# A change to a kernel

A Trainium2 kernel in raw Bass for eight cores. Each change is traced through the code before it is run; then its result is given, and at the end why.

## The inputs

From the reference program:

~~~python
D_MODEL = 1024
BATCH = 16
SEQ = 256
DEPTH = 1
DEC_BATCH = 2
DEC_SEQ = 1024
GRID_W = 64
D_CONV = D_MODEL
CONV_W = 3
DN_HEADS = 8
DN_HEAD_DIM = 128
D_DN = DN_HEADS * DN_HEAD_DIM
DN_CONV_W = 3
CHUNK = 64
D_FF = 2816
N_ADA = 9
N_IN = 3 * D_CONV + 4 * D_DN + 2 * D_MODEL + 4 * DN_HEADS
EPS = 1e-6
POS_BASE = 10000.0
def setup_inputs(seed: int = 0) -> dict:
    key = jax.random.key(seed)
    ks = jax.random.split(key, 32)
    f32 = jnp.float32
    L = DEPTH
    def nrm(k, shape, scale):
        return jax.random.normal(k, shape, f32) * scale
    dt = jnp.exp(jax.random.uniform(ks[18], (L, 2, DN_HEADS), f32, np.log(1e-3), np.log(1e-1)))
    return {
        'x_prompt': nrm(ks[0], (BATCH, SEQ, D_MODEL), 1.0),
        'x_sample': nrm(ks[1], (DEC_BATCH, DEC_SEQ, D_MODEL), 1.0),
        'state_dn_fwd': nrm(ks[2], (DEC_BATCH, L, DN_HEADS, DN_HEAD_DIM, DN_HEAD_DIM), 0.05),
        'state_dn_bwd': nrm(ks[3], (DEC_BATCH, L, DN_HEADS, DN_HEAD_DIM, DN_HEAD_DIM), 0.05),
        'c': nrm(ks[4], (DEC_BATCH, D_MODEL), 1.0),
        'c_ctx': nrm(ks[5], (D_MODEL,), 1.0),
        'ada_w': nrm(ks[6], (L, D_MODEL, N_ADA * D_MODEL), 0.5 * D_MODEL ** -0.5),
        'ada_b': nrm(ks[7], (L, N_ADA * D_MODEL), 0.02),
        'norm_ffn1': 1.0 + nrm(ks[8], (L, D_MODEL), 0.02),
        'ffn1_w_gate': nrm(ks[9], (L, D_MODEL, D_FF), D_MODEL ** -0.5),
        'ffn1_w_up': nrm(ks[10], (L, D_MODEL, D_FF), D_MODEL ** -0.5),
        'ffn1_w_down': nrm(ks[11], (L, D_FF, D_MODEL), D_FF ** -0.5),
        'norm_mix': 1.0 + nrm(ks[12], (L, D_MODEL), 0.02),
        'w_in': nrm(ks[13], (L, D_MODEL, N_IN), D_MODEL ** -0.5),
        'conv_w': nrm(ks[14], (L, CONV_W, D_CONV), CONV_W ** -0.5),
        'conv_out_w': nrm(ks[15], (L, D_CONV, D_MODEL), D_CONV ** -0.5),
        'dn_conv_w': nrm(ks[16], (L, DN_CONV_W, 3 * D_DN), DN_CONV_W ** -0.5),
        'dn_a_log': jnp.log(jax.random.uniform(ks[17], (L, 2, DN_HEADS), f32, 1.0, 16.0)),
        'dn_dt_bias': dt + jnp.log(-jnp.expm1(-dt)),
        'dn_norm_w': 1.0 + nrm(ks[19], (L, DN_HEAD_DIM), 0.02),
        'dn_out_w': nrm(ks[20], (L, D_DN, D_MODEL), D_DN ** -0.5),
        'w_o': nrm(ks[21], (L, D_MODEL, D_MODEL), D_MODEL ** -0.5),
        'norm_ffn2': 1.0 + nrm(ks[22], (L, D_MODEL), 0.02),
        'ffn2_w_gate': nrm(ks[23], (L, D_MODEL, D_FF), D_MODEL ** -0.5),
        'ffn2_w_up': nrm(ks[24], (L, D_MODEL, D_FF), D_MODEL ** -0.5),
        'ffn2_w_down': nrm(ks[25], (L, D_FF, D_MODEL), D_FF ** -0.5),
        'norm_f': 1.0 + nrm(ks[26], (D_MODEL,), 0.02),
    }
~~~

## The kernel

This version passes the check below. Parts that the changes do not touch are left out, as marked.

~~~python
import math
import numpy as np
from contextlib import ExitStack
import concourse.bass as bass
import concourse.mybir as mybir
from concourse.bass_utils import run_bass_kernel_spmd
F32 = mybir.dt.float32
BF16 = mybir.dt.bfloat16
AF = mybir.ActivationFunctionType
ALU = mybir.AluOpType
T = 1024
D = 1024
# ... lines 13 to 26 left out
    def up(self, key, by=1):
        self.n += by
        self.table[key] = self.n
        return self.sem, by
    def at(self, key):
        return self.sem, (self.table[key] if self.final else self.table.get(key, 1))
# ... lines 33 to 35 left out
    def wait_ge(self, sem, value):
        if self.past.get(sem.name, 0) < value:
            self.past[sem.name] = value
            self.e.wait_ge(sem, value)
def build_nc(final):
# ... lines 41 to 66 left out
    with ExitStack() as es:
# ... lines 68 to 85 left out
        scrb = [sb(f"scrb{i}", [128, T], BF16) for i in range(2)]
# ... lines 87 to 97 left out
        onesb = cb[:, 128:256]
# ... lines 99 to 103 left out
        def bank(i):
            return pst[i // 2][:, (i % 2) * 512:(i % 2) * 512 + 512]
# ... lines 106 to 188 left out
        sqb = [scrb[0][:], scrb[1][:], flat(ktok), zs]
# ... lines 190 to 225 left out
        ho_mm, ho_act, ho_dve = sig("out_norm_mm"), sig("out_norm_act"), sig("og")
# ... lines 227 to 280 left out
        def _(e):
# ... lines 282 to 292 left out
            def norm_sum(k, j):
                q.wait_ge(*nsq.at((k, j, 1)))
                for half in range(2):
                    i = e.matmul(bank(6 + half), lhsT=onesb, rhs=scrb[j % 2][:, half * 512:(half + 1) * 512], start=(j == 0), stop=(j == NT - 1))
                i.then_inc(*nmm.up((k, j)))
            def norm_last(k):
                for half in range(2):
                    q.wait_ge(*nsq.at((k, NT - 1, half)))
                    e.matmul(bank(6 + half), lhsT=onesb, rhs=scrb[(NT - 1) % 2][:, half * 512:(half + 1) * 512], start=False, stop=True).then_inc(*nmm.up((k, NT - 1, half)))
# ... lines 302 to 337 left out
            def half_sum(k, m):
                half, j = m // 8, m % 8
                q.wait_ge(*nsq.at((k, j, half)))
                e.matmul(bank(6 + half), lhsT=onesb, rhs=scrb[j % 2][:, half * 512:(half + 1) * 512], start=(j == 0), stop=(j == 7)).then_inc(*nmm.up((k, j, half)))
# ... lines 342 to 383 left out
            def square_sum(i):
                q.wait_ge(*pa_act.at((i, "sq")))
                q.wait_ge(*row_dve.at("rp"))
                for t in range(8):
                    col = (i // 8) * 64 + t * 8 + i % 8
                    m_ = e.matmul(bank(6)[:, col:col + 1], lhsT=sqb[i % 4][:, t * 128:(t + 1) * 128], rhs=onesb[:, 0:1], start=True, stop=True)
# ... lines 390 to 462 left out
                    q.wait_ge(*loaded(("ada", 10 + h)))
                    r = slot(("ada", 10 + h))
                    for t_ in range(4):
                        for c in range(8):
                            m_ = e.matmul(b[:, t_:t_ + 1], lhsT=r[:, c * 512 + t_ * 128:c * 512 + (t_ + 1) * 128], rhs=scb[:, c:c + 1], start=(c == 0), stop=(c == 7))
                else:
                    chunk, part = {"C": (("cxab", h), 0), "X": (("cxab", h), 1), "A": (("cxab", h), 2), "B": (("cxab", h), 3),
                                   "Z": (("zg", h - 1), 0), "G": (("zg", h - 1), 1)}[name[0]]
                    q.wait_ge(*loaded(chunk))
                    r = slot(chunk)
                    cols = half_of(name)[0]
                    for c in range(8):
                        m_ = e.matmul(b, lhsT=r[:, part * 1024 + c * 128:part * 1024 + (c + 1) * 128], rhs=uT[:, c, cols], start=(c == 0), stop=(c == 7))
                m_.then_inc(*f_mm.up(key))
            def kk(h, g):
                if g == 0:
                    q.wait_ge(*(w_act.at(h - 1) if h > 0 else pa_dve.at((22, "r"))))
                else:
                    q.wait_ge(*ya_dve.at((h, 1, 0, "a")))
                for p in range(4):
                    t = 4 * g + p
                    i = e.matmul(pst[0][:, p * 256:(p + 1) * 256], lhsT=kq[h][:, t, 0, :], rhs=kq[h][:, t, :, :].rearrange("p m n -> p (m n)"), start=True, stop=True)
                i.then_inc(*kk_mm.up((h, g)))
            def exponent(h, g, a):
                for d in range(2):
                    if a == "y":
                        if g == 0:
                            q.wait_ge(*(w_dve.at(h - 1) if h > 0 else pa_dve.at((23, "r"))))
                            q.wait_ge(*sel_done.at((h, 1)))
                        else:
                            q.wait_ge(*dx_act.at((h, d, 0, "a")))
                    else:
                        q.wait_ge(*dx_act.at((h, d, g, "y")))
                    ps = bank(2 + d)
                    f = fr[1 if a == "y" else 0]
                    e.matmul(ps, lhsT=sel[0:48, d, 0, :], rhs=f[0:48, g * 512:(g + 1) * 512], start=True, stop=False)
                    for p in range(4):
                        t = 4 * g + p
                        e.matmul(ps[:, p * 128:(p + 1) * 128], lhsT=f[:, t * 128:(t + 1) * 128], rhs=sel[:, d, 1, :], start=False, stop=False)
                    e.matmul(ps.rearrange("p (q n) -> p q n", q=4), lhsT=identb, rhs=over((neg_y if a == "y" else neg_a)[d], 4), start=False, stop=True).then_inc(*dx_mm.up((h, d, g, a)))
            def merge_m(h, lv):
                for d in range(2):
                    if lv == 0:
                        q.wait_ge(*ya_dve.at((h, d, 1, "yh")))
                        q.wait_ge(*ya_dve.at((h, 1, 1, "a")))
                        q.wait_ge(*dx_act.at((h, 1, 1, "a")))
                    elif lv == 1:
                        q.wait_ge(*m_dve.at((h, d, 0)))
                    else:
                        q.wait_ge(*r_act.at((h, d, lv - 1)))
                    for t in range(8):
                        if lv == 0:
                            i = e.matmul(pst[d][:, t * 128:(t + 1) * 128], lhsT=Yh[d][:, t, :], rhs=identb, start=True, stop=True)
                        else:
                            i = e.matmul(bank(2 * d + lv % 2)[:, t * 64:(t + 1) * 64], lhsT=Yh[d][:, t, :], rhs=blocks1(Rm[d], t, MERGE[lv], d), start=True, stop=True)
                    i.then_inc(*m_mm.up((h, d, lv)))
            def merge_r(h, lv):
                b = MERGE[lv]
                if lv < 6:
                    for d in range(2):
                        q.wait_ge(*m_dve.at((h, d, lv)))
                        if lv > 1:
                            q.wait_ge(*rt_act.at((h, d, lv - 1)))
                        for t in range(8):
                            i = e.matmul(bank(2 * d + 1 - lv % 2)[:, t * 64:(t + 1) * 64], lhsT=RT[d][:, t, :], rhs=blocks1(Mh[d], t, b, d), start=True, stop=True)
                        i.then_inc(*r_mm.up((h, d, lv)))
                for d in range(2):
                    q.wait_ge(*m_dve.at((h, d, lv)))
                    q.wait_ge(*aside.at((h, d, lv)))
                    if lv == 6:
                        q.wait_ge(*rt_act.at((h, d, 5)))
# ... lines 534 to 539 stand in the diff
                    q.wait_ge(*vt_act.at(h))
                    for t in range(8):
# ... lines 542 to 547 stand in the diff
                    for t in range(8):
                        i = e.matmul(pst[d][:, t * 128:(t + 1) * 128], lhsT=BEK[d][:, t, :], rhs=RT[d][:, t, :], start=True, stop=True)
                    i.then_inc(*w_mm.up((h, d)))
            def state(h, d, n):
                return s0h[h % 2][:, d, :] if n == 0 else Sbf[(n - 1) % 2][:, d, :]
            def scan_v(h, n):
                if n == 0:
                    q.wait_ge(*w_act.at(h))
                    q.wait_ge(*w_dve.at(h))
                    q.wait_ge(*tk_dve.at((h, 1, "kd")))
                    q.wait_ge(*ld_s0[h % 2].at(h))
                    if h > 0:
                        q.wait_ge(*s_new.at((h - 1, 7)))
                        q.wait_ge(*ho_dve.at((h - 1, "n")))
                    else:
                        q.wait_ge(*vt_act.at(7))
                        q.wait_ge(*row_act.at("fr1"))
                else:
                    q.wait_ge(*s_new.at((h, 1, n - 1) if n % 2 else (h, n - 1)))
                for d in range(2):
                    i = e.matmul(bank(7)[:, d * 128:(d + 1) * 128], lhsT=wT[d][:, (n, 7 - n)[d], :], rhs=state(h, d, n), start=True, stop=True)
                i.then_inc(*sc_v.up((h, n)))
            def scan_os(h, n):
                b = h % 2
                q.wait_ge(*vn_done.at((h, n)))
                for d in range(2):
                    i = e.matmul(bank(7)[:, 256 + d * 128:384 + d * 128], lhsT=kd[b][d][:, (n, 7 - n)[d], :], rhs=vnew[:, d, :], start=True, stop=True)
                i.then_inc(*sc_s.up((h, n)))
                if n > 0:
                    q.wait_ge(*(o_act if n <= 4 else o_dve).at((h, n - 1)))
                elif h > 0:
                    q.wait_ge(*o_dve.at((h - 1, 7)))
                for d in range(2):
                    t = (n, 7 - n)[d]
                    c = 128 * (d if n < 4 else 1 - d)
# ... lines 583 to 593 stand in the diff
                for g in range(2):
                    kk(h, g)
                    exponent(h, g, "y")
                    if h > 0:
                        scan_v(h - 1, g)
                    fill(h, ("X0", "X1")[g])
                    exponent(h, g, "a")
                    if h > 0:
                        scan_os(h - 1, g)
                    if g == 0:
                        fill(h, "C1")
                    else:
# ... lines 606 to 630 stand in the diff
                q.wait_ge(*loaded(("dn_out", j // 4)))
                q.wait_ge(*(ya.at(n - 5) if n < 13 else mi_b.at(n - 13)))
                for half in range(2):
                    for c in heads:
                        q.wait_ge(*ho_dve.at((c, "og")))
                        i = e.matmul(t4(ps[:, half * 512:(half + 1) * 512]), lhsT=r[:, c * 512 + c0:c * 512 + c0 + 128], rhs=kq[c][:, half * 4:half * 4 + 4, 0, :],
                                     start=(c == 0), stop=(c == 7))
                if heads[-1] == 7:
                    i.then_inc(*yb_mm.up(j))
            def tail(n):
                if n < 3:
                    q.wait_ge(*(f_dve.at((7, "B1")), w_act.at(7), w_dve.at(7))[n])
                elif n < 5:
                    q.wait_ge(*tl_act.at(n - 3))
                else:
                    q.wait_ge(*ya.at(n - 5))
                ps = tail_pair(n)
                j = (n - 2) % 8
                c0 = (j % 4) * 128
                if n < 2:
                    q.wait_ge(*loaded(("zg", 7)))
                    r = slot(("zg", 7))
                    dense(ps, lambda c: r[:, n * 1024 + c * 128:n * 1024 + (c + 1) * 128], ucol, 8).then_inc(*tl_mm.up(n))
                else:
                    q.wait_ge(*loaded(("conv_out", j // 4)))
                    r = slot(("conv_out", j // 4))
                    dense(ps, lambda c: r[:, c * 512 + c0:c * 512 + c0 + 128], lambda c: zc[:, c, :], 8).then_inc(*ya_mm.up(j))
            tail(0)
            for n in range(8):
                scan_v(7, n)
                tail(n + 1)
                scan_os(7, n)
            tail(9)
            out_norm(7)
            for part in (range(7), range(7, 8)):
                for n in range(10, 13):
                    dn_out(n, part)
            for n in range(13, 18):
                dn_out(n, range(8))
            for m in range(16):
                half, j = m // 8, m % 8
                c0 = (j % 4) * 128
                q.wait_ge(*loaded(("w_o", j // 4)))
                r = slot(("w_o", j // 4))
                q.wait_ge(*(mi_b.at(5 + m // 2) if m < 6 else xup.at((1, (m - 6) % 8, (m - 6) // 8))))
                for c in range(8):
                    q.wait_ge(*mi_a.at(c))
                    i = e.matmul(wo_bank(m), lhsT=r[:, c * 512 + c0:c * 512 + c0 + 128], rhs=mi[:, c, half * 512:(half + 1) * 512], start=(c == 0), stop=(c == 7))
                i.then_inc(*wo_mm.up((j, half)))
                half_sums(2, m)
            half_sum(2, 14)
            half_sum(2, 15)
            gate_up(1, 0, NFT)
            down(1, 2)
        @block.scalar
        def _(e):
            q = Lane(e)
            def square(k, j, half):
                c = slice(half * 512, half * 512 + 512)
                q.wait_ge(*(x_pos.at(j) if k == 0 else xup.at((k - 1, j, half))))
                if j >= 2:
                    q.wait_ge(*nmm.at((k, j - 2) if k == 0 else (k, j - 2, half)))
                e.activation(out=scrb[j % 2][:, c], in_=xT[:, j, c], func=AF.Square).then_inc(*nsq.up((k, j, half)))
            def rstd_of(k, half):
                c = slice(half * 512, half * 512 + 512)
                q.wait_ge(*nmm.at((k, NT - 1, half)))
                q.wait_ge(*const.at(1))
                e.activation(out=rstd[:, c], in_=bank(6 + half), func=AF.Ln, scale=1.0 / D, bias=epsc[:, 0:1]).then_inc(*rln.up((k, half)))
                q.wait_ge(*rln.at((k, half)))
                e.activation(out=rstd[:, c], in_=rstd[:, c], func=AF.Exp, scale=-0.5).then_inc(*rs.up((k, half)))
            def apply(k, j, half):
# ... lines 702 to 728 left out
            def gate(l):
                for half in range(2):
                    c = slice(half * 512, half * 512 + 512)
                    for ft in range(3):
# ... lines 733 to 735 left out
                        e.activation(out=scrb[ft % 2][:, c], in_=first_bank(2 * ft), func=AF.Silu).then_inc(*sg.up((l, ft) if half else (l, ft, 0)))
                for ft in range(3, NFT):
                    q.wait_ge(*g_mm.at((l, ft)))
                    q.wait_ge(*hm.at((l, ft - 2)))
                    e.activation(out=scrb[ft % 2][:], in_=gu_pair(2 * ft)[:], func=AF.Silu).then_inc(*sg.up((l, ft)))
# ... lines 741 to 763 left out
            def qkv_silu(i):
                q.wait_ge(*pa_dve.at((i, "conv")))
                if i < 16:
# ... lines 767 to 771 left out
                    e.activation(out=tiles8(sqb[i % 4]), in_=dst, func=AF.Square).then_inc(*pa_act.up((i, "sq")))
# ... lines 773 to 828 left out
                    elif h >= 2:
                        q.wait_ge(*sc_o.at((h - 2, 7)))
                    e.activation(out=qd[h % 2][d][:, tt, :], in_=t4(b), func=AF.Exp).then_inc(*f_act.up(key))
                elif name[0] == "Z":
                    if h > 1:
                        q.wait_ge(*ho_dve.at((h - 2, "og")))
                    e.activation(out=zs[:, cols], in_=b, func=AF.Silu).then_inc(*f_act.up(key))
                elif name[0] == "A":
                    q.wait_ge(*kk_mm.at((h, 1)))
                    q.wait_ge(*gc_dve.at((h, 1)))
                    e.activation(out=kq[h][:, tt, 1, :], in_=t4(b), func=AF.Sigmoid).then_inc(*f_act.up(key))
                else:
                    q.wait_ge(*us_mm.at((h - 1, 1)))
                    e.activation(out=vtok[h - 1][:, tt, :], in_=t4(b), func=AF.Sigmoid).then_inc(*f_act.up(key))
            def conv_mid(h):
                q.wait_ge(*f_dve.at((h, "X1")))
                if h > 0:
                    q.wait_ge(*f_dve.at((h - 1, "B1")))
                else:
                    q.wait_ge(*pa_act.at((23, "silu")))
                e.activation(out=scr[1][:], in_=scr[0][:], func=AF.Identity, scale=PT[:, 120 + h:121 + h]).then_inc(*cv_act.up((h, "mid")))
            def exponent(h, g, a):
                for d in range(2):
                    q.wait_ge(*dx_mm.at((h, d, g, a)))
                    if a == "a":
                        q.wait_ge(*ya_dve.at((h, d, g, "y")))
                    elif g == 1:
                        q.wait_ge(*ya_dve.at((h, d, 0, "a")))
                    elif h > 0:
                        q.wait_ge(*ya_dve.at((h - 1, d, 1, "a")))
                    e.activation(out=Dx[d], in_=bank(2 + d), func=AF.Exp).then_inc(*dx_act.up((h, d, g, a)))
            def merge_r(h, lv):
                b = MERGE[lv]
                if lv < 6:
                    for d in range(2):
                        q.wait_ge(*r_mm.at((h, d, lv)))
                        e.activation(out=blocks(Rm[d], b, d), in_=bank(2 * d + 1 - lv % 2).rearrange("p (t n b) -> p t n b", t=8, b=b), func=AF.Identity).then_inc(*r_act.up((h, d, lv)))
                for d in range(2):
                    q.wait_ge(*rt_mm.at((h, d, lv)))
                    e.activation(out=blocks(RT[d], b, 1 - d), in_=bank(2 * d + lv % 2).rearrange("p (t n b) -> p t n b", t=8, b=b), func=AF.Identity).then_inc(*rt_act.up((h, d, lv)))
            def u_out(h):
                q.wait_ge(*us_mm.at((h, 1)))
                if h > 0:
                    q.wait_ge(*vn_done.at((h - 1, 7)))
                e.activation(out=uv[:, 8:16, :], in_=t8(pst[1]), func=AF.Identity).then_inc(*u_act.up(h))
            def w_out(h):
                q.wait_ge(*w_mm.at((h, 0)))
                if h > 0:
                    q.wait_ge(*sc_v.at((h - 1, 7)))
                e.activation(out=flat(wT[0]), in_=pst[0][:], func=AF.Identity).then_inc(*w_act.up(h))
            def scan(h, n):
                if n < 4:
                    q.wait_ge(*sc_o.at((h, n)))
                    if h > 0:
                        q.wait_ge(*ho_dve.at((h - 1, "n")))
                    e.activation(out=pair_of(oacc, n), in_=bank(6)[:, 0:256].rearrange("p (t n) -> p t n", t=2), func=AF.Identity).then_inc(*o_act.up((h, n)))
            def out_sq(h):
                q.wait_ge(*o_dve.at((h, 7)))
                e.activation(out=scrb[1][:], in_=oacc[:], func=AF.Square).then_inc(*ho_act.up((h, "sq")))
            def out_rs(h):
                ps = pst[3]
                q.wait_ge(*ho_mm.at(h))
                e.activation(out=ps[:], in_=ps[:], func=AF.Ln, scale=1.0 / 128, bias=epsc[:, 0:1]).then_inc(*ho_act.up((h, "ln")))
                q.wait_ge(*ho_act.at((h, "ln")))
                e.activation(out=ps[:], in_=ps[:], func=AF.Exp, scale=-0.5).then_inc(*ho_act.up((h, "rs")))
            for h in range(H):
                fill(h, "T")
                for g in range(2):
                    exponent(h, g, "y")
                    exponent(h, g, "a")
                    if h > 0:
                        scan(h - 1, g)
                fill(h, "H0")
                fill(h, "H1")
                for lv in range(1, 7):
# ... lines 904 to 923 stand in the diff
                    q.wait_ge(*tl_mm.at(0))
                    q.wait_ge(*ho_dve.at((6, "og")))
                    e.activation(out=zs, in_=tail_pair(0)[:], func=AF.Silu).then_inc(*tl_act.up(0))
                elif n == 1:
                    q.wait_ge(*tl_mm.at(1))
                    e.activation(out=flat(vtok[7]), in_=tail_pair(1)[:], func=AF.Sigmoid).then_inc(*tl_act.up(1))
            out_sq(7)
            out_rs(7)
            norm(2)
            gate(1)
            q.wait_ge(*hm.at((1, NFT - 1)))
            norm(3)
        @block.vector
        def _(e):
            q = Lane(e)
            def derive_scale(k, normcol):
                e.scalar_tensor_tensor(out=modx[:, k * 8:k * 8 + 8], in0=mod[:, (3 * k + 1) * 8:(3 * k + 2) * 8], scalar=1.0,
                                       in1=PT[:, normcol:normcol + 8], op0=ALU.add, op1=ALU.mult).then_inc(*modx_done.up((k, 0)))
            def derive_gate(k, gscale):
                e.tensor_scalar(out=modx[:, 24 + k * 8:32 + k * 8], in0=mod[:, (3 * k + 2) * 8:(3 * k + 3) * 8], scalar1=gscale, scalar2=None,
                                op0=ALU.mult).then_inc(*modx_done.up((k, 1)))
                q.wait_ge(*modx_done.at((k, 1)))
            def ada(g0, g1):
                q.wait_ge(*ada_mm.at(g1 - 1))
                e.tensor_tensor(out=mod[:, g0 * 4:g1 * 4], in0=bank(7)[:, g0 * 4:g1 * 4], in1=PT[:, g0 * 4:g1 * 4], op=ALU.add).then_inc(*mod_done.up(g0))
                q.wait_ge(*mod_done.at(g0))
            def x_update(k, j, half):
                c, m = slice(half * 512, half * 512 + 512), half * 8 + j
                if k == 1:
                    q.wait_ge(*ld_x[j].at(1))
                    q.wait_ge(*wo_mm.at((j, half)))
                    ps = wo_bank(m)
                else:
                    q.wait_ge(*dn_mm.at((k // 2, j, half)))
                    ps = down_bank(k // 2, m)
                e.scalar_tensor_tensor(out=xT[:, j, c], in0=ps, scalar=modx[:, 24 + k * 8 + j:25 + k * 8 + j], in1=xT[:, j, c],
                                       op0=ALU.mult, op1=ALU.add).then_inc(*xup.up((k, j, half)))
            def normed(k, j, half):
                c = slice(half * 512, half * 512 + 512)
                q.wait_ge(*rs.at((k, half)))
                if k < 3:
                    if j >= 2:
                        q.wait_ge(*u_done.at((k, j - 2, half)))
                    e.scalar_tensor_tensor(out=scr[j % 2][:, c], in0=xT[:, j, c], scalar=modx[:, k * 8 + j:k * 8 + j + 1], in1=rstd[:, c],
                                           op0=ALU.mult, op1=ALU.mult).then_inc(*na.up((k, j, half)))
                else:
                    e.scalar_tensor_tensor(out=xT[:, j, c], in0=xT[:, j, c], scalar=PT[:, 96 + j:97 + j], in1=rstd[:, c], op0=ALU.mult, op1=ALU.mult).then_inc(*yt_done.up((j, half)))
            def update_and_norm(k):
                for j in range(NT):
                    x_update(k, j, 0)
                x_update(k, 0, 1)
                x_update(k, 1, 1)
                for j in range(NT):
                    normed(k + 1, j, 0)
                    if j % 2:
                        x_update(k, 2 + j // 2, 1)
                x_update(k, 6, 1)
                x_update(k, 7, 1)
                for j in range(NT):
                    normed(k + 1, j, 1)
            def up(l, f0, f1):
                if f0 == 0:
                    for half in range(2):
                        c = slice(half * 512, half * 512 + 512)
                        for ft in range(3):
                            key = (l, ft) if half else (l, ft, 0)
                            q.wait_ge(*sg.at(key))
                            q.wait_ge(*u_mm.at(key))
                            e.tensor_tensor(out=hT[:, ft, c], in0=scrb[ft % 2][:, c], in1=first_bank(2 * ft + 1), op=ALU.mult).then_inc(*hm.up(key))
                for ft in range(max(3, f0), f1):
                    q.wait_ge(*sg.at((l, ft)))
                    q.wait_ge(*u_mm.at((l, ft)))
                    e.tensor_tensor(out=hT[:, ft, :], in0=scrb[ft % 2][:], in1=gu_pair(2 * ft + 1)[:], op=ALU.mult).then_inc(*hm.up((l, ft)))
# ... lines 997 to 1150 left out
            def w_out(h):
                q.wait_ge(*w_mm.at((h, 1)))
                e.tensor_copy(out=flat(wT[1]), in_=pst[1][:]).then_inc(*w_dve.up(h))
            def scan_v(h, n):
                q.wait_ge(*sc_v.at((h, n)))
                e.tensor_tensor(out=vnew, in0=uv[:, n:16 - n:15 - 2 * n, :], in1=bank(7)[:, 0:256].rearrange("p (d n) -> p d n", d=2), op=ALU.subtract).then_inc(*vn_done.up((h, n)))
            def scan_os(h, n):
                q.wait_ge(*sc_s.at((h, n)))
                for d in range(2):
                    t = (n, 7 - n)[d]
                    cur = s0h[h % 2][:, d, :] if n == 0 else Sbf[(n - 1) % 2][:, d, :]
                    nxt = Sbf[n % 2][:, d, :]
                    gl = glc[:, t, d * 8 + h:d * 8 + h + 1]
                    ps = bank(7)[:, 256 + d * 128:384 + d * 128]
                    if n % 2 == 0:
                        e.scalar_tensor_tensor(out=nxt, in0=cur, scalar=gl, in1=ps, op0=ALU.mult, op1=ALU.add).then_inc(*s_new.up((h, d, n)))
                    else:
                        k = h * 4 + n // 2
                        if k > 0:
                            q.wait_ge(*st_state[d].at(k - 1))
                        e.scalar_tensor_tensor(out=So32[:, d, :], in0=cur, scalar=gl, in1=ps, op0=ALU.mult, op1=ALU.add).then_inc(*s_out.up((d, k)))
                if n % 2 == 1:
                    q.wait_ge(*s_out.at((1, h * 4 + n // 2)))
                    e.tensor_scalar(out=Sbf[n % 2], in0=So32, scalar1=cl[:, 5:6], scalar2=None, op0=ALU.mult).then_inc(*s_new.up((h, n)))
                if n >= 4:
                    q.wait_ge(*sc_o.at((h, n)))
                    if n == 4:
                        q.wait_ge(*o_act.at((h, 3)))
                    acc = pair_of(oacc, n)
                    e.tensor_tensor(out=acc, in0=acc, in1=bank(6)[:, 0:256].rearrange("p (t n) -> p t n", t=2), op=ALU.add).then_inc(*o_dve.up((h, n)))
            def out_norm(h):
                q.wait_ge(*ho_act.at((h, "rs")))
                e.scalar_tensor_tensor(out=oacc[:], in0=oacc[:], scalar=cl[:, 0:1], in1=pst[3][:], op0=ALU.mult, op1=ALU.mult).then_inc(*ho_dve.up((h, "n")))
                q.wait_ge(*ho_dve.at((h, "n")))
                q.wait_ge(*(f_act.at((h + 1, "Z1")) if h < 7 else tl_act.at(0)))
                e.tensor_tensor(out=kq[h][:, :, 0, :], in0=tiles8(oacc[:]), in1=tiles8(zs), op=ALU.mult).then_inc(*ho_dve.up((h, "og")))
            for i in range(24):
                qkv_taps(i)
                if i == 1:
                    q.wait_ge(*row_mm.at("rp"))
                    e.tensor_copy(out=RP, in_=bank(6)[:, 0:256].rearrange("p (t i) -> p t i", t=8)).then_inc(*row_dve.up("rp"))
                    q.wait_ge(*row_dve.at("rp"))
                    e.tensor_tensor(out=W0, in0=RP[:, :, 16:32], in1=cl[:, 16:32].unsqueeze(1).to_broadcast([128, 8, 16]), op=ALU.add).then_inc(*row_dve.up("dt"))
                elif i == 5:
                    q.wait_ge(*row_act.at("sp"))
                    e.scalar_tensor_tensor(out=G, in0=W0, scalar=-1.0, in1=AL.unsqueeze(1).to_broadcast([128, 8, 16]), op0=ALU.mult, op1=ALU.mult).then_inc(*row_dve.up("g"))
                    beta = colsT[:, 2, :].rearrange("p (t i) -> p t i", t=8)
                    e.tensor_scalar(out=BM, in0=beta, scalar1=1e-37, scalar2=None, op0=ALU.max).then_inc(*row_dve.up("bm"))
                elif i == 9:
                    q.wait_ge(*row_mm.at("cum"))
                    e.tensor_copy(out=GC, in_=bank(7)[:, 256:384].rearrange("p (t i) -> p t i", t=8)).then_inc(*row_dve.up("gc"))
                    q.wait_ge(*row_dve.at("gc"))
                    e.tensor_tensor(out=TG, in0=bank(7)[:, 384:512].rearrange("p (t i) -> p t i", t=8), in1=GC, op=ALU.subtract).then_inc(*row_dve.up("tg"))
                elif i == 20:
                    q.wait_ge(*row_act.at(("lq", 1)))
                    q.wait_ge(*row_dve.at("tg"))
                    e.scalar_tensor_tensor(out=Q4[:, :, 0, :], in0=LQ, scalar=-0.5, in1=GC, op0=ALU.mult, op1=ALU.add)
                    e.scalar_tensor_tensor(out=Q4[:, :, 2, :], in0=LK, scalar=-0.5, in1=GC, op0=ALU.mult, op1=ALU.add).then_inc(*row_dve.up("fy"))
                    e.scalar_tensor_tensor(out=LK, in0=LK, scalar=-0.5, in1=LB, op0=ALU.mult, op1=ALU.add).then_inc(*row_dve.up("lkb"))
                    q.wait_ge(*row_dve.at("lkb"))
                    e.tensor_tensor(out=KE, in0=LK, in1=TG, op=ALU.add)
                    e.tensor_tensor(out=Q4[:, :, 1, :], in0=LK, in1=GC, op=ALU.subtract)
                    e.tensor_tensor(out=Q4[:, :, 3, :], in0=LK, in1=GC, op=ALU.subtract).then_inc(*row_dve.up("py"))
                    q.wait_ge(*row_dve.at("py"))
                    e.tensor_copy(out=fsv[:, :, :, 0, :], in_=Q4).then_inc(*row_dve.up("hi"))
                    q.wait_ge(*row_dve.at("hi"))
                    e.tensor_tensor(out=T1, in0=Q4, in1=fsv[:, :, :, 0, :], op=ALU.subtract).then_inc(*row_dve.up("rest"))
                    q.wait_ge(*row_dve.at("rest"))
                    e.tensor_copy(out=fsv[:, :, :, 1, :], in_=T1).then_inc(*row_dve.up("mid"))
                    q.wait_ge(*row_dve.at("mid"))
                    e.tensor_tensor(out=T1, in0=T1, in1=fsv[:, :, :, 1, :], op=ALU.subtract).then_inc(*row_dve.up("rest2"))
                    q.wait_ge(*row_dve.at("rest2"))
                    e.tensor_copy(out=fsv[:, :, :, 2, :], in_=T1).then_inc(*row_dve.up("lo"))
            selector(0)
            q.wait_ge(*row_act.at("ke"))
            q.wait_ge(*st_x.at(7))
            for h in range(H):
                for g in range(2):
                    if g:
                        fill(h, "C1")
                    y_and_a(h, g, "y")
                    if h > 0:
                        scan_v(h - 1, g)
                    if not g:
                        fill(h, "C0")
                    fill(h, ("X0", "X1")[g])
                    y_and_a(h, g, "a")
                    y_hat(h, g)
# ... lines 1239 to 1248 stand in the diff
                        conv_taps(h, taps_left)
                    elif lv == 4:
                        conv_taps(h, taps_right)
                    elif lv == 5:
                        fill(h, "D")
# ... lines 1254 to 1261 stand in the diff
                fill(h, "B0")
                u_out(h)
                fill(h, "B1")
                w_out(h)
                for d in range(2):
                    k_decayed(h, d)
                if h > 0:
                    out_norm(h - 1)
            q.wait_ge(*f_dve.at((7, "D")))
            derive_gate(1, 1.0)
            derive_scale(2, 88)
            derive_gate(2, 0.5)
            def mix_a(j):
                q.wait_ge(*ya_mm.at(j))
                e.tensor_tensor(out=tiles8(mi[:, j, :]), in0=kq[j][:, :, 1, :], in1=t8(tail_pair(2 + j)), op=ALU.mult).then_inc(*ya.up(j))
            for n in range(8):
                scan_v(7, n)
                scan_os(7, n)
                if n >= 1:
                    mix_a(n - 1)
            mix_a(7)
            out_norm(7)
            for j in range(NT):
                q.wait_ge(*yb_mm.at(j))
                if j >= 2:
                    q.wait_ge(*mi_a.at(j - 2))
                e.tensor_tensor(out=scr[j % 2][:], in0=flat(vtok[j]), in1=tail_pair(10 + j)[:], op=ALU.mult).then_inc(*mi_b.up(j))
                q.wait_ge(*mi_b.at(j))
                e.tensor_tensor(out=mi[:, j, :], in0=mi[:, j, :], in1=scr[j % 2][:], op=ALU.add).then_inc(*mi_a.up(j))
            update_and_norm(1)
            up(1, 0, NFT)
            update_and_norm(2)
        @block.gpsimd
        def _(e):
            q = Lane(e)
            issued = [0]
            def load_to(n):
                while issued[0] < min(n, len(chunks)):
                    i = issued[0]
                    s = i % RING
                    src, width, _freed = chunks[i]
                    if i >= RING:
                        by, key = chunks[i - RING][2]
                        q.wait_ge(*by.at(key))
                    for c in range(8):
                        e.dma_start(out=ring[s][:, c * width // 8:(c + 1) * width // 8], in_=src[:, c * width // 8:(c + 1) * width // 8]).then_inc(*w_in_slot[s].up(i, 16))
                    issued[0] += 1
            def state(h):
                if h >= 2:
                    q.wait_ge(*sc_o.at((h - 2, 0)))
                    q.wait_ge(*s_new.at((h - 2, 1, 0)))
                e.dma_start(out=s0h[h % 2][:, 0, :], in_=s0f_in[h]).then_inc(*ld_s0[h % 2].up(h, 16))
                e.dma_start(out=s0h[h % 2][:, 1, :], in_=s0b_in[h]).then_inc(*ld_s0[h % 2].up(h, 16))
            e.dma_start(out=cb[:], in_=cb_in[:, :]).then_inc(*ld_c[3].up(0, 16))
            def load_down(l, j):
                if l == 0:
                    q.wait_ge(*u_done.at((0, 6, 1)))
                    q.wait_ge(*u_odd.at((0, 7, 1)))
                else:
                    q.wait_ge(*wo_mm.at((7, 1)))
                for c in range(8):
                    e.dma_start(out=wdn[:, j, c * 352:(c + 1) * 352], in_=w_down[l][j][:, c * 352:(c + 1) * 352]).then_inc(*ld_dn[j].up(l, 16))
            for j in range(NT):
                load_to(chunk_of[("gu", 0, 3 + j)] + 1)
                load_down(0, j)
            load_to(chunk_of[("cxab", 0)] + 1)
            q.wait_ge(*row_act.at("fr1"))
            for d in range(2):
                e.tensor_copy(out=Mh[d], in_=over(identb, 8)).then_inc(*aside.up((0, d, 1)))
            state(0)
# ... lines 1332 to 1481 left out
~~~

## The check

Each version is built for the chip and then run in the instruction-level simulator with its race detector on. The run must end, and the outputs must be finite and agree with the reference within bounds. A version can fail by a data race, a semaphore race, a deadlock, NaN or inf, wrong values, a read of memory that it has not written, or a refusal by the build. The simulator fills memory that was never written with NaN and refuses most reads of bytes that still belong to an earlier tile. The race detector takes semaphore waits and drains, with what follows from them, as order. Queue order serves between TensorE's matmuls and transposes, except in the row-tile case below; on another engine it does not order a compute instruction's write after an earlier compute instruction's read, whatever the distance. It also counts as data races, when nothing orders them, two engines on one PSUM bank and 32-partition quadrant, reads included; two matmuls from different row tiles of one tiling mode into one bank and quadrant; and two Pool instructions in which different Q7 cores both read or both write the same 16 partitions, the cores being counted from each operand's start partition. A wait on an engine's compute instruction covers its earlier compute instructions. Most reads of SBUF or PSUM bytes last written under another tensor's name are refused, padding included.

## Change 1, to the kernel above

~~~diff
--- before.py
+++ after.py
@@ -534,6 +534,11 @@
                     for t in range(8):
                         i = e.matmul(bank(2 * d + lv % 2)[:, t * 64:(t + 1) * 64], lhsT=Mh[d][:, t, :], rhs=blocks1(RT[d], t, b, 1 - d), start=True, stop=True)
                     i.then_inc(*rt_mm.up((h, d, lv)))
+            def out_norm(h):
+                q.wait_ge(*ho_act.at((h, "sq")))
+                for half in range(2):
+                    i = e.matmul(bank(6 + half), lhsT=onesb, rhs=scrb[1][:, half * 512:(half + 1) * 512], start=True, stop=True)
+                i.then_inc(*ho_mm.up(h))
             def solve(h):
                 for d in range(2):
                     q.wait_ge(*rt_act.at((h, d, 6)))
@@ -542,6 +547,8 @@
                         i = e.matmul(pst[d][:, t * 128:(t + 1) * 128], lhsT=RT[d][:, t, :], rhs=vtok[h][:, t, :], start=True, stop=True)
                     i.then_inc(*us_mm.up((h, d)))
                 fill(h, "B1")
+                if h > 0:
+                    out_norm(h - 1)
                 for d in range(2):
                     q.wait_ge(*(u_act if d else u_dve).at(h))
                     q.wait_ge(*tk_dve.at((h, d, "bek")))
@@ -583,11 +590,6 @@
                     e.matmul(bank(6)[:, c:c + 128], lhsT=state(h, d, n), rhs=qd[b][d][:, t, :], start=True, stop=False)
                     i = e.matmul(bank(6)[:, c:c + 128], lhsT=vnew[:, d, :], rhs=Am[b][d][:, t, :], start=False, stop=True)
                 i.then_inc(*sc_o.up((h, n)))
-            def out_norm(h):
-                q.wait_ge(*ho_act.at((h, "sq")))
-                for half in range(2):
-                    i = e.matmul(bank(6 + half), lhsT=onesb, rhs=scrb[1][:, half * 512:(half + 1) * 512], start=True, stop=True)
-                i.then_inc(*ho_mm.up(h))
             for h in range(H):
                 fill(h, "T")
                 fill(h, "C0")
@@ -606,25 +608,26 @@
                         fill(h, "H0")
                         fill(h, "H1")
                 merge_m(h, 0)
+                if h > 0:
+                    scan_v(h - 1, 2)
                 fill(h, "H2")
                 fill(h, "H3")
                 if h > 0:
+                    scan_os(h - 1, 2)
                     fill(h, "Z0")
                 for lv in range(1, 7):
                     merge_m(h, lv)
-                    if h > 0:
-                        scan_v(h - 1, lv + 1)
+                    if h > 0 and lv < 6:
+                        scan_v(h - 1, lv + 2)
                     name = ("Z1", "G0", "G1", "A0", "A1", "B0")[lv - 1]
                     if h > 0 or name[0] not in "ZG":
                         fill(h, name)
                     merge_r(h, lv)
-                    if h > 0:
-                        scan_os(h - 1, lv + 1)
+                    if h > 0 and lv < 6:
+                        scan_os(h - 1, lv + 2)
                     if lv == 4:
                         fill(h, "D")
                 solve(h)
-                if h > 0:
-                    out_norm(h - 1)
             def dn_out(n, heads):
                 j = n - 10
                 ps, r, c0 = tail_pair(n), slot(("dn_out", j // 4)), (j % 4) * 128
@@ -904,20 +907,22 @@
                     if lv == 1:
                         fill(h, "H2")
                         fill(h, "H3")
+                        if h > 0:
+                            scan(h - 1, 2)
                     if lv == 2:
                         conv_mid(h)
                     name = ("Z0", "Z1", "G0", "G1", "A0", "A1")[lv - 1]
                     if h > 0 or name[0] == "A":
                         fill(h, name)
                     merge_r(h, lv)
-                    if h > 0:
-                        scan(h - 1, lv + 1)
+                    if h > 0 and lv < 6:
+                        scan(h - 1, lv + 2)
                 if h > 0:
                     out_sq(h - 1)
                 u_out(h)
-                w_out(h)
                 if h > 0:
                     out_rs(h - 1)
+                w_out(h)
             for n in range(8):
                 scan(7, n)
                 if n == 0:
@@ -1239,10 +1244,13 @@
                     if h > 0:
                         scan_os(h - 1, g)
                 merge_m(h, 0)
+                if h > 0:
+                    scan_v(h - 1, 2)
+                    scan_os(h - 1, 2)
                 for lv in range(1, 7):
                     merge_m(h, lv)
-                    if h > 0:
-                        scan_v(h - 1, lv + 1)
+                    if h > 0 and lv < 6:
+                        scan_v(h - 1, lv + 2)
                     if lv == 2:
                         decays(h)
                     elif lv == 3:
@@ -1254,8 +1262,8 @@
                         k_scaled(h, 0)
                     elif lv == 6:
                         k_scaled(h, 1)
-                    if h > 0:
-                        scan_os(h - 1, lv + 1)
+                    if h > 0 and lv < 6:
+                        scan_os(h - 1, lv + 2)
                 if h + 1 < H:
                     q.wait_ge(*f_mm.at((h, "H3")))
                     selector(h + 1)
~~~

### Trace

1. The hunks in order.
   - Tensor: `out_norm` moves, unchanged, above `solve`. It writes banks 6 and 7 and reads `scrb[1]`.
   - Tensor `solve`: `out_norm(h - 1)` now sits after `fill(h, "B1")` and before the w matmuls; it used to follow `solve`.
   - Tensor main loop: scan step 2 moves before the level loop, around H2/H3. Levels 1 to 5 carry steps 3 to 7, and level 6 carries none.
   - Scalar: `scan(h - 1, 2)` follows H3, the levels use `lv + 2` for lv < 6, and `w_out` moves after `out_rs`.
   - Vector: scan step 2 follows `merge_m(h, 0)`, and the levels shift the same way.

2. Step coverage. Steps 0 and 1 run at g = 0, 1, step 2 before the levels (on Scalar at lv = 1, after H3), and lv = 1..5 gives 3..7. All eight steps run once, in order, on all three engines. No key is dropped or doubled: `sc_v`, `sc_s`, `sc_o`, `vn_done`, `s_new`, `s_out`, `o_act` and `o_dve` keep their counts and order. Head 7's own scan at the tail is unchanged.

3. Does step 2 deadlock between Tensor and Vector? Tensor order is `merge_m(h, 0)`, `scan_v(h-1, 2)`, H2, H3, `scan_os(h-1, 2)`, Z0, then `merge_m(h, 1)`. `scan_v` at n = 2 waits `s_new.at((h-1, 1))`, raised by Vector's `scan_os(h-1, 1)`, which comes before Vector's `merge_m(h, 0)`. Vector then runs `merge_m(h, 0)`, which needs Tensor's `m_mm`, already issued. Next it does `vn_done` for step 2, then waits `sc_s` for step 2. That needs Tensor past H2 and H3.
   Fills H2 and H3 take a bank whose choice is in omitted lines. Their consumer is Scalar, which runs H0, H1, then H2 and H3 at lv = 1 before `scan(h-1, 2)`. Scalar's H fills write `qd[h % 2]` and for h >= 2 wait `sc_o.at((h - 2, 7))`, long past. So H2 and H3 do not wait on Vector's step 2 by any printed line.

4. Does Scalar's `scan(h-1, 2)` block anything? It waits `sc_o.at((h-1, 2))`, raised by Tensor's `scan_os` after H3. That `scan_os` waits `vn_done` and `o_act.at((h-1, 1))`, which Scalar raised at g = 1. Z0 on Tensor follows and Scalar's Z0 comes at lv = 1. No loop appears.

5. Level lv = 1. Tensor runs `merge_m(h, 1)`, `scan_v(h-1, 3)`, Z1, `merge_r(h, 1)`, `scan_os(h-1, 3)`. `scan_v` at 3 waits `s_new.at((h-1, 2))`-family: n odd gives key `(h-1, 1, 2)`, raised by Vector's step 2 before its `merge_m(h, 1)`. Vector's order is `merge_m(h, 1)`, `scan_v` 3, `scan_os` 3, matching. At n = 4, Vector waits `o_act.at((h, 3))`, meaning head h-1 step 3, raised by Scalar at the end of lv = 1; Vector needs it in lv = 2. Scalar at lv = 2 runs `conv_mid`, which needs `f_dve (h, "X1")`, raised earlier.

6. Level 5 and 6. At lv = 5 step 7 finishes: `s_out`, `s_new (h-1, 7)`, `o_dve (h-1, 7)`. Vector's lv = 5 also runs `fill(h, "D")` before `scan_os` 7; Tensor issues D at lv = 4's end. At lv = 6 Vector has `k_scaled(h, 1)` only. Tensor's lv = 6 merge matmuls need `r_act`, `m_dve`, `rt_act` and `aside`, none of which is a scan key in the printed lines.

7. State buffers. Sbuf `s0h` is reloaded on `sc_o (h-2, 0)` and `s_new (h-2, 1, 0)`, both still at step 0. `Sbf` slots alternate as before. `vnew` is rewritten by step n + 1 after `sc_v (n+1)`; the Tensor reads of `vnew` for step n precede that matmul on the queue, and `sc_v` is a later Tensor increment, so the wait covers them. Tensor completes matmuls in program order, as the Trainium skill states on its TensorE page.

8. PSUM for the moved `out_norm(h - 1)`: it writes all of banks 6 and 7. Bank 7's last readers are Vector's step 7: the `So32` update, behind `s_out`, then `o_dve (h-1, 7)` later in that queue. Bank 6's last reader is that same `o_dve` add. Scalar's `out_sq` waits `o_dve.at((h, 7))` and raises `sq`, which Tensor waits. Scalar's own bank-6 reads for n < 4 precede `out_sq` on Scalar, and each was awaited through `o_act`. Do fills use bank 6 or 7? Their map is left out, but B0 and B1 previously ran while scan steps still held banks 6 and 7 (B0 was issued between `scan_v` 7 and `scan_os` 7), and B1 sat before `out_norm`, as now. No new overlap with a fill follows.

9. `scrb[1]`: `out_sq` writes it for h-1 and `ho_mm (h-2)` must precede. Scalar's `out_rs(h-2)` waited `ho_mm` a head earlier. Closed.

10. The tail end of a head. Tensor: u matmuls, `us_mm`, B1, `out_norm(h-1)` waiting `sq`, then w matmuls waiting `u_act` and `u_dve`. Scalar: `out_sq` (needs only `o_dve`), `u_out` (needs `us_mm (h, 1)` and `vn_done (h-1, 7)`), `out_rs` (needs `ho_mm (h-1)`), then `w_out` (needs `w_mm (h, 0)`).
    Can Tensor's B1 hang? Vector's queue is B0, `u_out`, B1, `w_out`, `k_decayed`, `out_norm(h-1)`. If B1's bank is freed by B0's reader, Vector gets B0 freely after Tensor's lv = 6 fill. Scalar's `out_rs` precedes `w_out`, and Tensor's `out_norm` precedes w matmuls, so the orders match. No cycle.

11. Next head: Scalar's Ln and Exp on `pst[3]` and Vector's `ho_dve "n"` read must finish before the next scan writes banks 6 and 7. `scan_v(h, 0)` for h > 0 waits `ho_dve.at((h - 1, "n"))`, as well as `w_act`, `w_dve`, `s_new (h-1, 7)`.
    Does `w_out` in its later slot lose a wait? Scalar's write of `wT[0]` waits `w_mm` and `sc_v (h-1, 7)`. Readers of `w_act` are Tensor's `kk(h+1, 0)` and `scan_v`, both waiting.

12. `oacc`. The next head's first Scalar write waits `ho_dve (h-1, "n")`, but `og` also reads `oacc` on Vector afterwards.
    `og` waits only `f_act (h+1, "Z1")`, where `out_norm(h-1)` gives `f_act (h, "Z1")`. Scalar's `scan(h, 0)` writes `oacc` after `sc_o (h, 0)`, which follows `vn_done (h, 0)`, a Vector instruction after `og`. A wait on it covers `og`. Closed.

13. `zs` and Z timing. Z0 for head h waits `ho_dve (h-2, "og")`, raised at the end of Vector's head h-1. Tensor's Z0 now follows `scan_os(h-1, 2)` rather than preceding it; its reader on Scalar sits at lv = 1 after `scan(h-1, 2)`. Same order on both.

14. Semaphore order: `ho_act`, `u_act` and `w_act` appear as separate signals or keyed counts. If `ho_act` is one counter, its sequence sq, ln, rs is unchanged. `nothing` else increments there. `vn_done (h-1, 7)` in `u_out` is met one level earlier.

15. Another check is bank use by H2/H3 while step 2 is in flight. Before, H fills ran between scan steps 1 and 2 with banks 6 and 7 holding step 1's data, whose `o_act` and `s_new` might be pending. Now they run between `scan_v` 2 and `scan_os` 2, like X and Z1 fills in other slots. The fill bank for H is in left-out lines; the waits there are unseen, and step 0's X0 fill sat in the same kind of window.

16. Weighing. Every scan step keeps its matching order across three queues, and the moved normalisation is guarded. The riskiest new access is `out_norm(h - 1)` writing banks 6 and 7 before the w matmuls; it closes on `q.wait_ge(*ho_act.at((h, "sq")))`, which itself follows `o_dve (h, 7)`. A residual doubt is the hidden fill bank map. The forecast is a pass.

Verdict before the run: it passes the check (chance of passing: 80 in 100).

### Result

The version passed the check. It also gave the right result on a Trainium2 chip.

## Why change 1 passed

A near version deadlocked:

~~~text
DeadlockException: Deadlock detected!
simulate(): machine quiescent with 5 timeline(s) still parked — deadlock:
  Core 0: ACT waits for PE, PE waits for ACT.
  Core 0: ACT is stuck at I-10076 (EventSemaphore, just before kernel.py:887): s_scan_o_mm (Sem188) is 2 and must be >= 3. PE I-3079 (Matmult, kernel.py:591) would add 1, but comes 17 instructions after I-3062, where PE is stuck; 61 more instructions would add to it.
  Core 0: PE is stuck at I-3062 (EventSemaphore, just before kernel.py:475): s_fill_act (Sem163) is 10 and must be >= 11. ACT I-10079 (Activation, kernel.py:834) would add 1, but comes 3 instructions after I-10076, where ACT is stuck; 73 more instructions would add to it.
[cut]
~~~

From that version to this one:

~~~diff
--- before.py
+++ after.py
@@ -614,6 +614,6 @@
                 fill(h, "H3")
                 if h > 0:
+                    scan_os(h - 1, 2)
                     fill(h, "Z0")
-                    scan_os(h - 1, 2)
                 for lv in range(1, 7):
                     merge_m(h, lv)
@@ -904,10 +904,10 @@
                 fill(h, "H0")
                 fill(h, "H1")
-                if h > 0:
-                    scan(h - 1, 2)
                 for lv in range(1, 7):
                     if lv == 1:
                         fill(h, "H2")
                         fill(h, "H3")
+                        if h > 0:
+                            scan(h - 1, 2)
                     if lv == 2:
                         conv_mid(h)
~~~

The tightest place is step 2 of head h-1's scan, newly placed among the fills. Tensor now runs H2, H3, `scan_os(h - 1, 2)`, then `fill(h, "Z0")`. Scalar runs `fill(h, "H2")`, `fill(h, "H3")`, then `scan(h - 1, 2)`. Each queue stops at its first unmet wait, so two queues that need each other must meet the shared work in an agreeing order.

The near version broke that. Scalar had `scan(h - 1, 2)` ahead of H2 and H3, and Tensor had Z0 ahead of `scan_os(h - 1, 2)`. The message shows Scalar holding for `s_scan_o_mm` 3 while it is 2, so head 0's third step, h = 1. Tensor holds for `s_fill_act` 11 while it is 10; the blamed increment is three instructions behind Scalar's own block. The matmul at line 475 is in the C/X/A/B/Z/G branch, so the stuck fill is Z0. The missing count is H2's: line 834 is Scalar's `qd` activation, and H2 is the first fill behind Scalar's scan wait. That Z0 waits for this count in order to reuse H2's bank is likely; those lines are left out.

Now H2 and H3 are consumed before Scalar waits for step 2, and step 2 is issued before Z0 waits. By this cycle either move alone would suffice (not run). The rule comes from the message together with the queue order in the code.

The trace in hindsight. The forecast was right. Steps 3 and 4 decided it: they set H2 and H3 before Scalar's step-2 wait and Tensor's `scan_os` before Z0. They did not name the edge from Z0 back to Scalar's H2 that made the near version hang; step 13 only noted the agreeing order.

Step 6 is false in "At lv = 6 Vector has `k_scaled(h, 1)` only": `merge_m(h, 6)` also runs there. Step 11's list of `w_act` readers leaves out `tail(1)`, which waits `w_act.at(7)`. Step 12's "`og` waits only" is too narrow, since `og` also waits `ho_dve.at((h, "n"))`. None of these changes the verdict.

Steps 3, 8, 10 and 15 leaned on the left-out fill bank map and its waits. The pass settles those doubts for the simulator, and the chip run gave the right result.

To carry over. When scan steps are moved among fills on several in-order queues, list for each pair of engines the order of the scan waits and of the fills that may reuse a bank, and check that no queue waits for work the other has placed behind its own wait.
